# A change to a kernel

A Trainium2 kernel in raw Bass. Each change is traced through the code before it is run; then its result is given, and at the end why.

## The inputs

From the reference program:

~~~python
D_MODEL = 1024
BATCH = 1
SEQ = 1024
DEPTH = 1
CHUNK = 64
Q_BLOCK = 128
EPS = 1e-6
DA_HEADS = 4
DA_HEAD_DIM = 64
DA_V_DIM = 2 * DA_HEAD_DIM
DA_QK = DA_HEADS * 2 * DA_HEAD_DIM
DA_WIDTH = DA_HEADS * DA_V_DIM
GDN_HEADS = 4
GDN_K_DIM = 128
GDN_V_DIM = 128
GDN_QK = GDN_HEADS * GDN_K_DIM
GDN_WIDTH = GDN_HEADS * GDN_V_DIM
CONV_WIDTH = 4
N_BRANCHES = 2
D_IN = 2 * DA_QK + 2 * DA_WIDTH + 2 * GDN_QK + 2 * GDN_WIDTH + 2 * GDN_HEADS + N_BRANCHES * D_MODEL
kernel_name = "hybrid_diffattn_gdn_gated_merge"
_drawn_inputs = setup_inputs
def setup_inputs(seed: int = 0) -> dict:
    key = jax.random.key(seed)
    ks = jax.random.split(key, 16)
    f32 = jnp.float32
    x = jax.random.normal(ks[0], (BATCH, SEQ, D_MODEL), f32)
    norm_w = 1.0 + 0.02 * jax.random.normal(ks[1], (DEPTH, D_MODEL), f32)
    w_in = jax.random.normal(ks[2], (DEPTH, D_MODEL, D_IN), f32) * D_MODEL ** -0.5
    da_q_gain = 1.0 + 0.02 * jax.random.normal(ks[3], (DEPTH, DA_HEAD_DIM), f32)
    da_k_gain = 1.0 + 0.02 * jax.random.normal(ks[4], (DEPTH, DA_HEAD_DIM), f32)
    da_lambda = 0.1 * jax.random.normal(ks[5], (DEPTH, 4, DA_HEAD_DIM), f32)
    da_out_gain = 1.0 + 0.02 * jax.random.normal(ks[6], (DEPTH, DA_V_DIM), f32)
    gdn_conv_w = jax.random.normal(ks[7], (DEPTH, CONV_WIDTH, 2 * GDN_QK + GDN_WIDTH), f32) * CONV_WIDTH ** -0.5
    gdn_a_log = jnp.log(jax.random.uniform(ks[8], (DEPTH, GDN_HEADS), f32, 1.0, 16.0))
    dt = jnp.exp(jax.random.uniform(ks[9], (DEPTH, GDN_HEADS), f32, math.log(1e-3), math.log(1e-1)))
    gdn_dt_bias = dt + jnp.log(-jnp.expm1(-dt))
    gdn_norm_w = 1.0 + 0.02 * jax.random.normal(ks[10], (DEPTH, GDN_V_DIM), f32)
    w_up_da = jax.random.normal(ks[11], (DEPTH, DA_WIDTH, D_MODEL), f32) * DA_WIDTH ** -0.5
    w_up_gdn = jax.random.normal(ks[12], (DEPTH, GDN_WIDTH, D_MODEL), f32) * GDN_WIDTH ** -0.5
    w_out = jax.random.normal(ks[13], (DEPTH, D_MODEL, D_MODEL), f32) * D_MODEL ** -0.5
    return {"x": x, "norm_w": norm_w, "w_in": w_in, "da_q_gain": da_q_gain,
            "da_k_gain": da_k_gain, "da_lambda": da_lambda, "da_out_gain": da_out_gain,
            "gdn_conv_w": gdn_conv_w, "gdn_a_log": gdn_a_log, "gdn_dt_bias": gdn_dt_bias,
            "gdn_norm_w": gdn_norm_w, "w_up_da": w_up_da, "w_up_gdn": w_up_gdn, "w_out": w_out}
def setup_inputs(seed=0):
    import zlib
    import numpy as np
    out = dict(_drawn_inputs(seed))
    spreads = {}
    factors = {'norm_w': 3.653,
     'da_q_gain': 8.0,
     'da_k_gain': 8.0,
     'da_lambda': 3.821,
     'da_out_gain': 8.0,
     'gdn_norm_w': 8.0}
    for name, (base, spread) in spreads.items():
        noise = np.random.default_rng([zlib.crc32(name.encode()), seed]).standard_normal(out[name].shape)
        drawn = base * np.exp(spread * noise) if base else spread * noise
        out[name] = __import__('jax').numpy.asarray(drawn.astype(out[name].dtype))
    for name, factor in factors.items():
        out[name] = (out[name] * factor).astype(out[name].dtype)
    return out
~~~

## The kernel

This version passes the check below. Parts that the changes do not touch are left out, as marked.

~~~python
import math
from contextlib import ExitStack
import concourse.bass as bass
from concourse import mybir
F32 = mybir.dt.float32
F32R = mybir.dt.float32r
ALU = mybir.AluOpType
ACT = mybir.ActivationFunctionType
AX = mybir.AxisListType
P = 128
SEQ, DM = 1024, 1024
NT = SEQ // P
NK = DM // P
HALF = 512
CHUNK = 64
HEADS = 4
HD = 128
SUB = 64
# ... lines 19 to 28 left out
LEVELS = 3
NEG = -1.0e30
class Signal:
    def __init__(self, sem, per=1, lead=0):
        self.sem, self.per, self.lead = sem, per, lead
    def at(self, step, k=None):
        return step * self.per + (self.lead + (self.per if k is None else k))
def hybrid_block(nc, x, norm_w, w_in, da_q_gain, da_k_gain, da_lambda, da_out_gain, conv_w,
                 gdn_a_log, gdn_dt_bias, gdn_norm_w, w_up_da, w_up_gdn, w_out, out):
    ctx = ExitStack()
    with ctx:
        def sig(name, per=1, lead=0):
            return Signal(ctx.enter_context(nc.semaphore(name)), per, lead)
        def sb(scope, name, shape, dt=F32):
            return scope.enter_context(nc.sbuf_tensor(name, shape, dt))
# ... lines 44 to 54 left out
        ident = sb(ctx, "ident", [P, P])
        tri = sb(ctx, "tri", [P, P])
        all_ones = sb(ctx, "all_ones", [P, P])
        vec_rows = sb(ctx, "vec_rows", [64, P])
        vec = sb(ctx, "vec", [P, 64])
        half_conv = sb(ctx, "half_conv", [P, 12, TAPS])
        gain_b = sb(ctx, "gain_b", [P, 1])
        gain_a = sb(ctx, "gain_a", [P, 1])
        gain_qk = sb(ctx, "gain_qk", [P, 1])
        neg_lam = sb(ctx, "neg_lam", [P, 1])
        mask_lhs = sb(ctx, "mask_lhs", [P, P])
        neg_rows = sb(ctx, "neg_rows", [P, CHUNK])
        ones1 = sb(ctx, "ones1", [P, 1])
        token_scalars = sb(ctx, "token_scalars", [P, 8, NT, HEADS])
        a_dt = sb(ctx, "a_dt", [P, 2, HEADS])
        neg_half = sb(ctx, "neg_half", [P, 64])
        lam_rows = sb(ctx, "lam_rows", [P, 4, SUB])
        lam_junk = sb(ctx, "lam_junk", [P, SUB])
        lam_s = sb(ctx, "lam_s", [P, 4])
# ... lines 74 to 84 stand in the diff
        S = sb(scope_ab, "S", [P, HEADS, P])
        masks = sb(scope_ab, "masks", [P, 2, P])
        mask_neg = sb(scope_ab, "mask_neg", [P, P])
        unit = sb(scope_ab, "unit", [P, BLK])
        neg_unit = sb(scope_ab, "neg_unit", [P, 1])
        block_of = sb(scope_ab, "block_of", [P, N_BLK])
        even_odd = sb(scope_ab, "even_odd", [P, 2])
        scope = ExitStack()
        pre = sb(scope, "pre", [P, TAPS - 1 + SEQ])
        acc = sb(scope, "acc", [P, SEQ])
        th = sb(scope, "th", [P, SEQ])
        cw = sb(scope, "cw", [P, TAPS])
        ab_rows = sb(scope, "ab_rows", [8, SEQ])
        ab = sb(scope, "ab", [P, NT, 8])
        qk_st = sb(scope, "qk_st", [P, 2, 8, P])
# ... lines 100 to 105 left out
        scope = ExitStack()
# ... lines 107 to 110 left out
        at = sb(scope, "at", [P, 2, HEADS, P])
# ... lines 112 to 136 left out
        scope = ExitStack()
# ... lines 138 to 144 left out
        k_tok = sb(scope, "k_tok", [P, NT, 2, SUB])
# ... lines 146 to 159 left out
        scope = ExitStack()
# ... lines 161 to 165 left out
        scope = ExitStack()
        x_res = sb(scope, "x_res", [P, NT, DM])
        out_sb = sb(scope, "out_sb", [P, NT, DM])
        scope.close()
        m32 = zv[:, 0:8, :]
        vec_loaded = sig("vec_loaded")
        lam_loaded = sig("lam_loaded")
        ab_loaded = sig("ab_loaded")
        x_loaded = [sig(f"x_loaded{b}", 16) for b in range(NT)]
        consts_ready = sig("consts_ready")
        vec_T = sig("vec_T")
        vec_ready = sig("vec_ready")
        lam_sums = sig("lam_sums")
        lam_exp = sig("lam_exp")
        lam_ready = sig("lam_ready")
        row_sq_dve = sig("row_sq_dve")
# ... lines 182 to 188 stand in the diff
        w_loaded = [sig(f"w_loaded{b}", 16) for b in range(2)]
        w_hi_ready = sig("w_hi_ready")
        w_lo_ready = sig("w_lo_ready", lead=2)
        w_used = sig("w_used", lead=2)
        proj_half0 = sig("proj_half0")
        proj_out = sig("proj_out", 2, lead=2)
        conv_w_ready = sig("conv_w_ready")
        conv_acc = sig("conv_acc", TAPS, lead=TAPS)
        conv_th = sig("conv_th", lead=1)
        conv_done = sig("conv_done", lead=1)
        z_th_ready = sig("z_th_ready")
        z_silu = sig("z_silu", lead=1)
        ab_T = sig("ab_T")
        a2_dve = sig("a2_dve")
        a2_act = sig("a2_act")
# ... lines 204 to 289 left out
        m_hi_ready = sig("m_hi_ready")
        m_lo_ready = sig("m_lo_ready")
        x_res_loaded = sig("x_res_loaded", 16 * NT)
        out_mm = sig("out_mm", NT - 1)
        out_sum = sig("out_sum", NT, lead=NT)
        stored = sig("stored", 16)
        G_AB, G_ZB, G_FILL = 12, 13, 17
        G_QK = G_FILL + 2 * NT - 1
        G_C = G_QK + 2
        LAST_TILES = 3
        G_END = G_C + 4 * (HEADS - 1) + LAST_TILES
        PAIR_D = G_END
        PAIR_E = PAIR_D + NK
        passed = sig("passed")
        def settle(eng):
# ... lines 305 to 311 stand in the diff
        B_AT = {"state": 0, "products": 5, "v_new": 8, "update": 14, "X": 52, "Y4": 57, "X4": 62, "V4": 66, "out": 66,
                "Y5": 70, "X5": 75, "V5": 79, "Y6": 83, "V6": 87}
        def b_place(t, what):
            if t < 0:
                return 0 if what == "products" else B_AT[what] + B_FIRST - B_STEPS
            if t == NT - 1 and what == "out":
                return B_FIRST + t * B_STEPS + B_AT["X"]
            return B_FIRST + t * B_STEPS + B_AT[what]
        def b_events():
            events = []
            for g in range(B_TILES):
                events += [(48 * g + 24, "split", g, 0), (48 * g + 36, "take", g, 0),
                           (48 * g + 48, "take", g, 1), (48 * g + 48, "split", g, 1)]
            return events
        C_START, C_TILE = (24, 16, 8), (6, 5, 4, 3)
# ... lines 327 to 350 left out
        VEC_ROWS = [(0, conv_w[0].rearrange("w (c p) -> (w c) p", p=P)), (48, norm_w[0].rearrange("(k p) -> k p", p=P)),
                    (56, gdn_norm_w), (57, da_out_gain), (58, da_q_gain), (59, da_k_gain)]
# ... lines 353 to 361 left out
        def h_bank(n):
            return n if n < NK else (2 + n - NK if n < NK + 6 else n - NK - 4)
# ... lines 364 to 372 left out
        g_dram_rows = g_dram.ap().rearrange("t h n -> (t h) n")
        gate_b_flat = gate_b[:, :, :].rearrange("p n s -> p (n s)")
        block = ctx.enter_context(nc.Block())
        @block.sync
        def _(sp):
            def load_slab(pair, b, src):
                sp.wait_ge(w_lo_ready.sem, w_lo_ready.at(pair * 2 + (b - 2)))
                settle(sp)
                dst = w_raw[:, b, :]
                if len(src.shape) == 3:
                    dst = dst.rearrange("p (k n) -> p k n", k=src.shape[1])
                sp.dma_start(dst, src).then_inc(w_loaded[b].sem, 16)
            def load_tile(pair, col):
                for b in range(2):
                    load_slab(pair, b, w_in_k[:, 4 * b:4 * b + 4, bass.ds(col, P)])
# ... lines 388 to 398 stand in the diff
            sp.dma_start(a_dt[:, 1, :], gdn_dt_bias.broadcast_to([P, HEADS])).then_inc(ab_loaded.sem, 16)
            with sp.Fori(1, 12) as j:
                load_tile(j, j * P + COL_QB)
            load_tile(G_AB, COL_AB)
            with sp.Fori(0, HEADS) as j:
                load_tile(j + G_ZB, j * P + (COL_QB + 3 * WIDTH))
            def store_gate(t):
                sp.wait_ge(proj_out.sem, proj_out.at(t * 2 + (G_FILL + 1)))
                settle(sp)
                sp.dma_start(gate_dram_flat[bass.ds(t * P, P), :], gate_st[:, :]).then_inc(gate_stored.sem, 16)
            load_tile(G_FILL, COL_VA)
            load_tile(G_FILL + 1, COL_GATE)
            with sp.Fori(1, NT - 1) as t:
                load_tile(t * 2 + G_FILL, t * P + COL_VA)
                store_gate(t - 1)
# ... lines 414 to 418 left out
            with sp.Fori(1, HEADS) as h:
                load_tile(h * 4 + (G_C - 4), h * P + COL_QA)
                load_tile(h * 4 + (G_C - 3), h * P + COL_KA)
                for i in range(2):
                    load_tile(h * 4 + (G_C - 2 + i), h * P + (COL_GATE + DM + (HEADS * i - 1) * P))
            for i in range(2):
                load_tile(G_C + 4 * (HEADS - 1) + i, COL_GATE + DM + (HEADS * i + HEADS - 1) * P)
# ... lines 426 to 429 left out
            def load_gate(j, b):
                sp.wait_ge(gate_stored.sem, gate_stored.at(NT - 2))
                sp.wait_ge(c_y.sem, c_y.at(HEADS * NT - 1))
                sp.wait_ge(d_gated.sem, d_gated.at(j * 2 + (b - 2)))
                settle(sp)
                sp.dma_start(gate_a[:, b, :], gate_dram_flat[bass.ds((j * 2 + b) * P, P), :]).then_inc(gate_loaded[b].sem, 16)
            with sp.Fori(0, NK // 2 - 1) as j:
# ... lines 437 to 442 left out
            for c in range(2):
                for k in range(NK):
                    load_slab(PAIR_E + c * NK // 2 + k // 2, k % 2, w_out_k[:, k, c * HALF:(c + 1) * HALF])
                    for t in {7: [NT - 2, NT - 1]}.get(k, [k - 1] if k else []) if c == 0 else []:
                        sp.wait_ge(w_used.sem, w_used.at(PAIR_E * 2 - 1))
                        sp.wait_ge(d_gated.sem, d_gated.at(NK - 1))
                        sp.dma_start(x_res[:, t, :], x_t[:, t, :]).then_inc(x_res_loaded.sem, 16)
                    if c == 1:
                        sp.wait_ge(out_sum.sem, out_sum.at(0, k + 1))
                        sp.dma_start(out_t[:, k, 0:HALF], out_sb[:, k, 0:HALF]).then_inc(stored.sem, 16)
            for t in range(NT):
                sp.wait_ge(out_sum.sem, out_sum.at(1, t + 1))
                sp.dma_start(out_t[:, t, HALF:DM], out_sb[:, t, HALF:DM]).then_inc(stored.sem, 16)
            sp.wait_ge(stored.sem, stored.at(2 * NT - 1))
        @block.gpsimd
        def _(pool):
            made = [0]
            def link(ins):
                made[0] += 1
                ins.then_inc(consts_ready.sem, 1)
                pool.wait_ge(consts_ready.sem, made[0])
            pool.sem_inc(w_lo_ready.sem, w_lo_ready.lead)
            pool.sem_inc(qk_pow.sem, qk_pow.lead)
            link(pool.memset(ident[:, :], 0.0))
            link(pool.affine_select(out=ident[:, :], in_=ident[:, :], compare_op=ALU.not_equal, fill=1.0,
# ... lines 468 to 478 left out
            assert made[0] == N_CONSTS
# ... lines 480 to 483 left out
            def row_pow(t):
                pool.wait_ge(row_ms_ready.sem, row_ms_ready.at(t))
                pool.tensor_tensor(row_r[:, t:t + 1], row_ms[:, t:t + 1], neg_half[:, 0:1], ALU.pow)\
                    .then_inc(row_r_ready.sem, 1)
# ... lines 488 to 563 left out
                                       neg_half[:, 0:2 * NT], ALU.pow).then_inc(c_r.sem, 1)
                stream("start", 0)
                stream("start", 1)
                for t in range(NT):
                    stream("scores", t)
                    pool.wait_ge(c_oms.sem, c_oms.at(h * NT + t))
                    pool.tensor_tensor(at_s[:, 4:5], at_s[:, 3:4], neg_half[:, 0:1], ALU.pow).then_inc(c_opow.sem, 1)
                    stream("output", t)
            with pool.Fori(0, HEADS - 1) as h:
                head(h, False)
            head(HEADS - 1, True)
            with pool.Fori(0, NK) as p:
                for b in range(2):
                    split_lo(p + (PAIR_D + 1), b)
            with pool.Fori(0, NK - 1) as p:
                for b in range(2):
# ... lines 580 to 589 stand in the diff
            act.sem_inc(c_pT_sb.sem, c_pT_sb.lead)
            act.sem_inc(c_vtok.sem, c_vtok.lead)
            act.sem_inc(st_sq.sem, st_sq.lead)
            def split_hi(pair, b):
                act.wait_ge(w_loaded[b].sem, w_loaded[b].at(pair))
                act.wait_ge(w_used.sem, w_used.at(pair * 2 + (b - 2)))
# ... lines 596 to 632 stand in the diff
            act.activation(lam_s[:, 2:4], lam_s[:, 0:2], ACT.Exp).then_inc(lam_exp.sem, 1)
            def take_bank(dst, g, pair, half, func=ACT.Copy, scale=1.0):
                if half == 0:
                    act.wait_ge(proj_half0.sem, proj_half0.at(g))
                else:
                    act.wait_ge(w_used.sem, w_used.at(pair * 2 + 1))
                n = dst.shape[0]
                settle(act)
                act.activation(dst, PS[0:n, half, :], func, scale=scale).then_inc(proj_out.sem, 1)
            def conv_tile(g):
                split_hi(g + 1, 0)
                act.wait_ge(conv_acc.sem, conv_acc.at(g - 1))
                for half in range(2):
                    at = TAPS - 1 + half * HALF
                    take_bank(pre[:, at:at + HALF], g, g, half)
# ... lines 648 to 660 left out
            act.activation(log1p[:, 2, :, :], log1p[:, 1, :, :], ACT.Exp, scale=-1.0).then_inc(a2_act.sem, 1)
            act.activation(log1p[:, 7, :, :], ab[:, :, HEADS:2 * HEADS], ACT.Exp, scale=-1.0).then_inc(a2_act.sem, 1)
            def z_tile(j):
                split_hi(j + (G_ZB + 1), 0)
                for half in range(2):
# ... lines 666 to 668 left out
                    act.activation(sq8[:, half, :, :].rearrange("p c d -> p (c d)"), banks(2 + 2 * half), ACT.Square)\
# ... lines 670 to 676 left out
                act.activation(th[:, :], zv_flat[:, bass.ds(j * SEQ, SEQ)], ACT.Tanh, scale=0.5).then_inc(z_th_ready.sem, 1)
# ... lines 678 to 712 left out
            def decay_row(t):
# ... lines 714 to 720 left out
                act.activation(egl[:, t % 2, :], qd[:, :, P - 1], ACT.Copy).then_inc(eg_ready.sem, 1)
                if t + 1 < NT:
                    load_grow(t + 1)
            def take_X(t):
                act.wait_ge(x0_T.sem, x0_T.at(t))
                act.activation(X[:, :, :], bank4(2), ACT.Copy).then_inc(x0_ready.sem, 1)
            def take_Y(t, n):
                act.wait_ge(y_mm.sem, y_mm.at(t, n))
                rows = slice(CHUNK, P) if n == LEVELS else slice(0, P)
                act.activation(Y[rows, :], PS[rows, 3, 0:HEADS * CHUNK], ACT.Copy).then_inc(y_ready.sem, 1)
            def take_V(t, n):
                act.wait_ge(v_mm.sem, v_mm.at(t, n))
                level = 3 + n
                act.activation(halves(V[:, :, :], level, 1), halves(bank4(5), level, 1), ACT.Copy).then_inc(v_ready.sem, 1)
            def take_corner(t):
                act.wait_ge(v_mm.sem, v_mm.at(t, LEVELS))
                act.activation(V[0:CHUNK, :, CHUNK:P], PS[0:CHUNK, 4, 0:HEADS * CHUNK].rearrange("p (h n) -> p h n", h=HEADS),
                               ACT.Copy, scale=-1.0).then_inc(v_ready.sem, 1)
            def scaled_k(t):
# ... lines 740 to 742 left out
                for h in range(HEADS):
                    act.activation(k_tail[:, t % 2, h, :], bank4(2)[:, h, :], ACT.Copy, scale=token_scalars[:, 4, t, h:h + 1])\
                        .then_inc(kv_scaled.sem, 1)
            def scaled_v(t):
# ... lines 747 to 751 left out
                for h in range(HEADS):
                    act.activation(v_in[:, h, :], bank4(3)[:, h, :], ACT.Copy, scale=token_scalars[:, 2, t, h:h + 1])\
                        .then_inc(kv_scaled.sem, 1)
            def take_v_new(t):
# ... lines 756 to 758 left out
                act.activation(v_new[:, :, :], bank4(7), ACT.Copy).then_inc(vnew_ready.sem, 1)
            def out_squares(t):
                act.wait_ge(o_mm.sem, o_mm.at(t))
                for h in range(HEADS):
                    if h == 0 and t > 0:
                        act.wait_ge(on_T.sem, on_T.at(t - 1))
                    act.activation(on_b[:, h, :], bank4(6)[:, h, :], ACT.Square, accum_out=o_ss[:, h:h + 1])\
# ... lines 766 to 804 left out
            def head(h, last):
# ... lines 806 to 820 left out
                for s in (1, 0):
                    act.wait_ge(c_kT1.sem, c_kT1.at(h, 2 - s))
                    act.activation(qk_sq[:, s, :], banks(4 - 2 * s), ACT.Square).then_inc(c_sq.sem, 1)
                act.wait_ge(c_z.sem, h + 1)
                settle(act)
                act.activation(z_th[:, :], zv_flat[:, bass.ds(h * SEQ + 8 * SEQ, SEQ)], ACT.Tanh, scale=0.5)\
# ... lines 827 to 830 left out
                act.activation(v_tok[:, :, :].rearrange("p t d -> p (t d)"), banks(6), ACT.Copy).then_inc(c_vtok.sem, 1)
                act.wait_ge(c_kT2.sem, c_kT2.at(h))
                act.activation(k_hi[:, :], banks(2), ACT.Copy, scale=gain_qk[:, 0:1]).then_inc(c_kT.sem, 1)
                def exps(t):
# ... lines 835 to 838 left out
                    for m in range(2):
                        act.activation(prob[:, m, 0:n], banks(2 + 2 * m)[:, 0:n], ACT.Exp, bias=nm[:, m:m + 1],
                                       scale=r_qk[:, 0, t, m:m + 1], accum_out=l_sum[:, m:m + 1]).then_inc(c_p.sem, 1)
                exps(0)
                stream("start", 1)
                for t in range(NT):
# ... lines 845 to 848 left out
                    act.activation(probT[:, 0:t + 1, :].rearrange("p t d -> p (t d)"), banks(6)[:, 0:n], ACT.Copy)\
# ... lines 850 to 854 left out
                    act.activation(o_junk[:, :], PS[:, 6, 0:P], ACT.Square, accum_out=at_s[:, 0:1]).then_inc(c_oss.sem, 1)
# ... lines 856 to 861 left out
            for i, half, k in Y_ORDER:
                toks = slice(half * HALF, (half + 1) * HALF)
                act.activation(y_hi[:, 4 * i + k, toks], zv[:, (8, 0)[i] + k, toks], ACT.Copy).then_inc(yhi_ready.sem, 1)
            def round_m(n):
                act.wait_ge(d_gated.sem, d_gated.at(n))
                settle(act)
                act.activation(h_hi_flat[:, bass.ds(n * SEQ, SEQ)], zv_flat[:, bass.ds(n * SEQ, SEQ)], ACT.Copy, scale=0.5)\
                    .then_inc(m_hi_ready.sem, 1)
            split_hi(PAIR_D + 1, 0)
            split_hi(PAIR_D + 1, 1)
            with act.Fori(1, NK) as n:
                split_hi(n + (PAIR_D + 1), 0)
                round_m(n - 1)
                split_hi(n + (PAIR_D + 1), 1)
            act.wait_ge(d_gated.sem, d_gated.at(NK - 1))
            act.activation(h_hi[:, NK - 1, :], m32[:, NK - 1, :], ACT.Copy, scale=0.5).then_inc(m_hi_ready.sem, 1)
            with act.Fori(0, NK - 1) as p:
                for b in range(2):
                    split_hi(p + (PAIR_E + 1), b)
        @block.tensor
        def _(pe):
            pe.sem_inc(w_used.sem, w_used.lead)
            for s_ in (c_kT1, c_pT, c_o, st_T):
                pe.sem_inc(s_.sem, s_.lead)
# ... lines 886 to 909 stand in the diff
                yield None
                pe.matmul(dst, w, lo, start=False, stop=False)
                yield None
                mm = pe.matmul(dst, lo_w, hi, start=False, stop=last)
                yield mm
            def projection(g, pair, first=False):
                order = [(0, 0), (1, 0), (0, 1), (1, 1)] if first else [(0, 0), (0, 1), (1, 0), (1, 1)]
                for kh, half in order:
                    pe.wait_ge(w_lo_ready.sem, w_lo_ready.at(pair * 2 + kh))
                    if kh == 0:
                        pe.wait_ge(proj_out.sem, proj_out.at(g - 1, half + 1))
                    for k in range(4):
                        if first:
                            pe.wait_ge(h_lo_ready.sem, h_lo_ready.at(half * NK + 4 * kh + k))
                        cols = slice(k * P, (k + 1) * P)
                        toks = slice(half * HALF, (half + 1) * HALF)
                        steps = three_passes(PS[:, half, :], w_hi[:, kh, cols], w_lo[:, kh, cols],
                                             h_hi[:, 4 * kh + k, toks], h_lo[:, 4 * kh + k, toks],
                                             kh == 0 and k == 0, kh == 1 and k == 3)
                        for mm in steps:
                            if mm is not None and k == 3:
                                if half == 1:
                                    mm.then_inc(w_used.sem, 1)
                                elif kh == 1:
                                    mm.then_inc(proj_half0.sem, 1)
                            yield
            def whole(steps):
                for _ in steps:
                    pass
            def take(steps, n):
# ... lines 940 to 954 stand in the diff
                fill = projection(j + G_ZB, j + G_ZB)
                take(fill, 12)
                if between is not None:
                    between()
                take(fill, 14)
                for b in range(2):
                    pe.wait_ge(st_ready.sem, st_ready.at(j * 2 + b))
                    pe.wait_ge(st_sq.sem, st_sq.at(j * 2 + (b - 2)))
                    for c in range(8):
                        last = pe.transpose(PS[:, 2 + 2 * b + c // 4, (c % 4) * P:(c % 4 + 1) * P], qk_st[:, b, c, :], ident[:, :])
                    last.then_inc(st_T.sem, 1)
                    take(fill, 6 if b == 0 else 48)
            def ab_transposes():
                pe.wait_ge(proj_out.sem, proj_out.at(G_AB))
                for t in range(NT):
                    last = pe.transpose(PS[:, 6, t * 8:(t + 1) * 8], ab_rows[:, t * P:(t + 1) * P], ident[0:8, 0:8])
# ... lines 971 to 997 left out
            def products(t):
# ... lines 999 to 1004 left out
                each_head(lambda h: pe.transpose(bank4(2)[:, h, :], k(h), ident[:, :]), kv_T)
                each_head(lambda h: pe.transpose(bank4(3)[:, h, :], v(h), ident[:, :]), kv_T)
# ... lines 1007 to 1029 left out
            def out_transpose(t):
# ... lines 1031 to 1033 left out
                each_head(lambda h: pe.transpose(bank4(7)[:, h, :], on_b[:, h, :], ident[:, :]), on_T)
            def first_X(t):
                pe.wait_ge(v0_ready.sem, v0_ready.at(t))
                pe.wait_ge(kv_scaled.sem, kv_scaled.at(t, HEADS))
                each_head(lambda h: pe.transpose(bank4(2)[:, h, :], V[:, h, :], ident[:, :]), x0_T)
# ... lines 1039 to 1055 left out
            def level_V(t, n):
                pe.wait_ge(x_ready.sem, x_ready.at(t, n))
                each_head(lambda h: pe.transpose(bank4(5)[:, h, :], X[:, h, :], ident[:, :]), v_mm)
# ... lines 1059 to 1104 left out
            def qk_transposes(h):
                pe.wait_ge(c_p.sem, c_p.at(h * NT - 1))
                pe.wait_ge(proj_out.sem, proj_out.at(h * 4 + (G_C - 3)))
                for s in (1, 0):
                    for t in range(NT):
                        mm = pe.transpose(PS[:, 4 - 2 * s + t // 4, (t % 4) * P:(t % 4 + 1) * P],
                                          qk_raw[:, s, t * P:(t + 1) * P], ident[:, :])
                    mm.then_inc(c_kT1.sem, 1)
            def out_transpose(st):
                pe.wait_ge(c_on.sem, c_on.at(st))
                pe.transpose(PS[:, 7, 0:P], on_a[:, :], ident[:, :]).then_inc(c_oT.sem, 1)
            def head(h, last):
# ... lines 1117 to 1120 left out
                for t in range(NT):
                    mm = pe.transpose(PS[:, 6 + t // 4, (t % 4) * P:(t % 4 + 1) * P], v_st[:, t * P:(t + 1) * P], ident[:, :])
                mm.then_inc(c_vT.sem, 1)
                take(fill, start[1])
                pe.wait_ge(c_ktok.sem, c_ktok.at(h))
                for t in range(NT):
                    mm = pe.transpose(PS[:, 2 + t // 4, (t % 4) * P:(t % 4 + 1) * P],
                                      k_tok[:, t, :, :].rearrange("p s d -> p (s d)"), ident[:, :])
                mm.then_inc(c_kT2.sem, 1)
# ... lines 1130 to 1133 left out
                def scores(t):
                    n = (t + 1) * P
                    q_cols = slice(t * P, (t + 1) * P)
                    rows = [slice(m * SUB, (m + 1) * SUB) for m in range(2)]
                    pe.wait_ge(c_p.sem, c_p.at(h * NT + t - 1, 2))
                    for at in range(0, n, HALF):
                        to = min(at + HALF, n)
                        for q, k, first in ((q_hi, k_hi, True), (q_hi, k_lo, False), (q_lo, k_hi, False)):
                            for m in range(2):
                                pe.matmul(PS[:, 2 + 2 * m + at // HALF, 0:to - at], q[rows[m], q_cols], k[rows[m], at:to],
                                          start=first, stop=False, skip_group_check=True)
                    end = (n - 1) % HALF + 1
                    for m in range(2):
                        pe.matmul(PS[:, 2 + 2 * m + (n - 1) // HALF, end - CHUNK:end], mask_lhs[rows[m], :],
                                  neg_rows[rows[m], :], start=False, stop=True, skip_group_check=True)\
                            .then_inc(c_s.sem, 1)
                scores(0)
                for t in range(NT):
# ... lines 1152 to 1163 left out
                    for k in range(t + 1):
                        mm = pe.transpose(PS[:, 6 + k // 4, (k % 4) * P:(k % 4 + 1) * P], prob_c[:, k * P:(k + 1) * P], ident[:, :])
                    mm.then_inc(c_pT.sem, 1)
                    take(fill, tile[2])
                    pe.wait_ge(c_pT_sb.sem, c_pT_sb.at(st))
                    for k in range(t + 1):
                        mm = pe.matmul(PS[:, 6, 0:P], probT[:, k, :], v_tok[:, k, :], start=(k == 0), stop=(k == t))
                    mm.then_inc(c_o.sem, 1)
# ... lines 1172 to 1185 left out
            with pe.Fori(0, NK) as n:
                for i in range(2):
                    pe.wait_ge(w_lo_ready.sem, w_lo_ready.at(n * 2 + (PAIR_D * 2 + i)))
                    for half in range(2):
                        pe.wait_ge(d_gated.sem, d_gated.at(n - 1, 1 + half + 2 * i))
                        for k in range(4):
                            pe.wait_ge(ylo_ready.sem, ylo_ready.at(Y_ORDER.index((i, half, k))))
                            cols, toks = slice(k * P, (k + 1) * P), slice(half * HALF, (half + 1) * HALF)
                            for mm in three_passes(PS[:, 2 + 2 * i + half, :], w_hi[:, i, cols], w_lo[:, i, cols],
                                                   y_hi[:, 4 * i + k, toks], y_lo[:, 4 * i + k, toks], k == 0, k == 3):
                                if mm is not None and k == 3:
                                    mm.then_inc((d_up if half == 0 else w_used).sem, 1)
            pe.wait_ge(proj_out.sem, proj_out.at(G_END - 1))
            with pe.Fori(0, 2) as c:
                for k in range(NK):
# ... lines 1201 to 1204 left out
                    for t in order:
# ... lines 1206 to 1212 left out
                        mm = pe.matmul(PS[:, t, :], h_lo[:, k, toks], w_hi[:, b, :], start=False, stop=(k == NK - 1))
                        if t == order[-1]:
                            mm.then_inc(w_used.sem, 1)
                        elif k == NK - 1:
                            mm.then_inc(out_mm.sem, 1)
        @block.vector
        def _(dve):
            for s_ in (conv_acc, conv_done, z_silu, c_z, c_ms, st_sum, c_pc, c_on, c_y, d_gated, out_sum):
                dve.sem_inc(s_.sem, s_.lead)
            def channel_parameters():
                dve.wait_ge(vec_T.sem, 1)
                dve.tensor_copy(vec[:, 0:60], PS[:, 7, 0:60]).then_inc(vec_ready.sem, 1)
                dve.wait_ge(vec_ready.sem, 1)
                dve.tensor_scalar(half_conv[:, :, :].rearrange("p c w -> p w c"),
                                  vec[:, 0:48].rearrange("p (w c) -> p w c", c=12), 0.5, None, ALU.mult).then_inc(vec_ready.sem, 1)
                dve.tensor_scalar(gain_b[:, :], vec[:, 56:57], 0.5, None, ALU.mult).then_inc(vec_ready.sem, 1)
                dve.tensor_scalar(gain_a[:, :], vec[:, 57:58], 0.5 * (1.0 - LAMBDA_INIT), None, ALU.mult).then_inc(vec_ready.sem, 1)
                dve.scalar_tensor_tensor(out=gain_qk[:, :], in0=vec[:, 58:59], scalar=SUB ** -0.5, in1=vec[:, 59:60],
                                         op0=ALU.mult, op1=ALU.mult).then_inc(vec_ready.sem, 1)
            def square_rows(t):
# ... lines 1233 to 1244 stand in the diff
                dve.wait_ge(h_hi_ready.sem, h_hi_ready.at(n))
                dve.scalar_tensor_tensor(out=h_lo[:, k, toks], in0=PS[:, h_bank(n), :], scalar=vec[:, 48 + k:49 + k],
                                         in1=h_hi[:, k, toks].bitcast(F32), op0=ALU.mult, op1=ALU.subtract)\
# ... lines 1248 to 1268 stand in the diff
                    dve.wait_ge(lam_sums.sem, 1)
                dve.tensor_tensor_reduce(lam_junk[:, :], lam_rows[:, 2 * i, :], lam_rows[:, 2 * i + 1, :], 1.0, 0.0,
                                         ALU.mult, ALU.add, lam_s[:, i:i + 1]).then_inc(lam_sums.sem, 1)
            dve.wait_ge(lam_exp.sem, 1)
            dve.tensor_tensor(neg_lam[:, :], lam_s[:, 3:4], lam_s[:, 2:3], ALU.subtract).then_inc(lam_ready.sem, 1)
            dve.wait_ge(lam_ready.sem, 1)
            dve.tensor_scalar(neg_lam[:, :], neg_lam[:, :], -LAMBDA_INIT, None, ALU.add).then_inc(lam_ready.sem, 1)
            dve.wait_ge(consts_ready.sem, N_CONSTS)
            dve.reduce_sum(unit[:, :], ident[:, :].rearrange("p (b i) -> p i b", i=BLK), AX.X).then_inc(units_ready.sem, 1)
            dve.reduce_sum(block_of[:, :], ident[:, :].rearrange("p (b i) -> p b i", i=BLK), AX.X).then_inc(units_ready.sem, 1)
            dve.tensor_scalar(mask_neg[:, :], tri[:, :], -1.0, -NEG, ALU.add, ALU.mult).then_inc(units_ready.sem, 1)
            dve.wait_ge(units_ready.sem, 3)
            dve.tensor_scalar(neg_unit[:, :], unit[:, 0:1], -1.0, None, ALU.mult).then_inc(units_ready.sem, 1)
            dve.reduce_sum(even_odd[:, :], block_of[:, :].rearrange("p (q e) -> p e q", e=2), AX.X).then_inc(units_ready.sem, 1)
            dve.wait_ge(h_lo_ready.sem, h_lo_ready.at(2 * NK - 1))
            dve.memset(pre[:, 0:TAPS - 1], 0.0).then_inc(pre_zero.sem, 1)
            dve.wait_ge(pre_zero.sem, 1)
            dve.wait_ge(vec_ready.sem, 5)
            with dve.Fori(0, 12) as c:
# ... lines 1288 to 1292 left out
                for tap in range(TAPS):
                    src = pre[:, tap:tap + SEQ]
                    if tap == 0:
                        ins = dve.tensor_scalar(acc[:, :], src, cw[:, 0:1], None, ALU.mult)
                    else:
                        dve.wait_ge(conv_acc.sem, conv_acc.at(c, tap))
                        ins = dve.scalar_tensor_tensor(out=acc[:, :], in0=src, scalar=cw[:, tap:tap + 1], in1=acc[:, :],
                                                       op0=ALU.mult, op1=ALU.add)
                    ins.then_inc(conv_acc.sem, 1)
                dve.wait_ge(conv_th.sem, conv_th.at(c))
                dve.scalar_tensor_tensor(out=conv_flat[:, bass.ds(c * SEQ, SEQ)], in0=th[:, :], scalar=1.0, in1=acc[:, :],
                                         op0=ALU.add, op1=ALU.mult).then_inc(conv_done.sem, 1)
# ... lines 1305 to 1309 left out
            def z_tile(j):
                for b in range(2):
# ... lines 1312 to 1316 left out
                    dve.tensor_scalar(qk_ms[:, b, :], qk_ms[:, b, :], EPS, None, ALU.add).then_inc(st_sum.sem, 1)
                dve.wait_ge(z_th_ready.sem, z_th_ready.at(j))
                z = zv_flat[:, bass.ds(j * SEQ, SEQ)]
                dve.scalar_tensor_tensor(out=z, in0=th[:, :], scalar=1.0, in1=z, op0=ALU.add, op1=ALU.mult)\
# ... lines 1321 to 1335 left out
            link(dve.tensor_tensor(L[0], ab[:, :, 0:HEADS], bc(a_dt[:, 1, :]), ALU.add))
# ... lines 1337 to 1340 left out
            link(dve.tensor_scalar(L[3], L[2], 2.0, None, ALU.add))
# ... lines 1342 to 1344 left out
            link(dve.tensor_scalar(L[5], L[4], 2.0 / 15, 2.0 / 13, ALU.mult, ALU.add))
            for n in (11, 9, 7, 5, 3, 1):
                link(dve.tensor_tensor(L[5], L[5], L[4], ALU.mult))
                link(dve.tensor_scalar(L[5], L[5], 2.0 / n, None, ALU.add))
            link(dve.tensor_tensor(L[5], L[5], L[3], ALU.mult))
            link(dve.scalar_tensor_tensor(out=L[5], in0=L[0], scalar=0.0, in1=L[5], op0=ALU.max, op1=ALU.add))
            link(dve.scalar_tensor_tensor(out=T[6], in0=L[5], scalar=-1.0, in1=bc(a_dt[:, 0, :]), op0=ALU.mult, op1=ALU.mult))
            assert done[0] == A2_G, done[0]
            link(dve.tensor_scalar(L[6], L[7], 1.0, None, ALU.add))
# ... lines 1354 to 1386 left out
            def rest(t):
                dve.wait_ge(kv_scaled.sem, kv_scaled.at(t))
                dve.wait_ge(ks_mm.sem, ks_mm.at(t))
                for h in range(HEADS):
                    dve.scalar_tensor_tensor(out=r_in[:, h, :], in0=bank4(7)[:, h, :], scalar=scalar(3, t, h), in1=v_in[:, h, :],
                                             op0=ALU.mult, op1=ALU.add).then_inc(r_ready.sem, 1)
# ... lines 1393 to 1395 left out
            def triangles(t):
# ... lines 1397 to 1408 left out
                dve.scalar_tensor_tensor(out=u_diag[:, :, :], in0=u_quad[:, :, BLK:2 * BLK], scalar=even_odd[:, 1:2],
                                         in1=u_diag[:, :, :], op0=ALU.mult, op1=ALU.add).then_inc(u_diag_ready.sem, 1)
# ... lines 1411 to 1417 left out
            def first_column(t):
# ... lines 1419 to 1422 left out
                dve.scalar_tensor_tensor(out=v_diag[:, :, 1:BLK], in0=u_rows[0][:, :, :], scalar=neg_unit[:, 0:1],
                                         in1=unit[:, 1:BLK].unsqueeze(1).broadcast_to([P, HEADS, BLK - 1]),
                                         op0=ALU.mult, op1=ALU.add).then_inc(v_diag_ready.sem, 1)
# ... lines 1426 to 1441 left out
            def carried(t):
                dve.wait_ge(s_mm.sem, s_mm.at(t))
                if t > 0:
                    dve.wait_ge(sg_ready.sem, sg_ready.at(t))
                    dve.tensor_tensor(S[:, :, :], Sg[:, :, :], bank4(7), ALU.add).then_inc(s_ready.sem, 1)
                else:
                    dve.tensor_copy(S[:, :, :], bank4(7)).then_inc(s_ready.sem, 1)
            def out_mean(t):
# ... lines 1450 to 1455 left out
                dve.tensor_scalar(o_ms[:, :], o_ms[:, :], 1.0 / HD, EPS, ALU.mult, ALU.add).then_inc(o_ms_ready.sem, 1)
# ... lines 1457 to 1501 left out
            def head(h):
# ... lines 1503 to 1507 left out
                for s in (1, 0):
                    dve.wait_ge(c_sq.sem, c_sq.at(h, 2 - s))
                    ms = r_ms[:, s, :, :].rearrange("p t s -> p (t s)")
                    dve.reduce_sum(ms, qk_sq[:, s, :].rearrange("p (n d) -> p n d", d=SUB), AX.X).then_inc(c_ms.sem, 1)
                    dve.wait_ge(c_ms.sem, c_ms.at(h, 3 - 2 * s))
                    dve.tensor_scalar(ms, ms, 1.0 / SUB, EPS, ALU.mult, ALU.add).then_inc(c_ms.sem, 1)
                dve.wait_ge(c_r.sem, c_r.at(h, 1))
                dve.wait_ge(c_kT1.sem, c_kT1.at(h))
                dve.tensor_tensor(k_tok[:, :, :, :], banks(2).rearrange("p (t s d) -> p t s d", s=2, d=SUB),
                                  r_qk[:, 1, :, :].unsqueeze(3).broadcast_to([P, NT, 2, SUB]), ALU.mult)\
# ... lines 1518 to 1520 left out
                dve.scalar_tensor_tensor(out=z, in0=z_th[:, :], scalar=1.0, in1=z, op0=ALU.add, op1=ALU.mult)\
# ... lines 1522 to 1536 left out
                def combine(t):
# ... lines 1538 to 1549 left out
                    dve.scalar_tensor_tensor(out=prob_c[:, 0:n], in0=prob[:, 1, 0:n], scalar=at_s[:, 8:9],
                                             in1=prob[:, 0, 0:n], op0=ALU.mult, op1=ALU.add).then_inc(c_pc.sem, 1)
                maxima(0)
                combine(0)
                for t in range(NT):
# ... lines 1555 to 1561 left out
                    dve.tensor_scalar(at_s[:, 3:4], at_s[:, 2:3], EPS, None, ALU.add).then_inc(c_oms.sem, 1)
# ... lines 1563 to 1588 left out
            def merge(n, gates_b):
# ... lines 1590 to 1592 left out
                for i, g in enumerate((g_a, g_b)):
                    if i == 0 and n < NK - 1:
                        dve.wait_ge(gate_loaded[n % 2].sem, gate_loaded[n % 2].at(n // 2))
                    for half in range(2):
# ... lines 1597 to 1600 left out
                        dve.scalar_tensor_tensor(out=g[half], in0=g[half], scalar=1.0, in1=PS[:, 2 + 2 * i + half, :],
                                                 op0=ALU.add, op1=ALU.mult).then_inc(d_gated.sem, 1)
                    if i == 0 and n > 0:
                        m_rest(n - 1)
                for half in range(2):
                    dve.wait_ge(d_gated.sem, d_gated.at(n, 3 + half))
                    dve.tensor_tensor(zv_flat[:, bass.ds(n * SEQ + half * HALF, HALF)], g_a[half], g_b[half], ALU.add)\
# ... lines 1608 to 1612 left out
            for c in range(2):
                for t in range(NT):
# ... lines 1615 to 1619 left out
                    dve.tensor_tensor(out_sb[:, t, cols], PS[:, t, :], x_res[:, t, cols], ALU.add).then_inc(out_sum.sem, 1)
_INS = ["x", "norm_w", "w_in", "da_q_gain", "da_k_gain", "da_lambda", "da_out_gain", "gdn_conv_w",
        "gdn_a_log", "gdn_dt_bias", "gdn_norm_w", "w_up_da", "w_up_gdn", "w_out"]
def kernel(**inputs):
# ... lines 1624 to 1628 left out
    for name in _INS:
        a = _np.ascontiguousarray(inputs[name])
        arrays[f"in_{name}"] = a
        args.append(nc.dram_tensor(f"in_{name}", a.shape, F32, kind="ExternalInput").ap())
    args.append(nc.dram_tensor("out_0", (1, SEQ, DM), F32, kind="ExternalOutput").ap())
# ... lines 1634 to 1636 left out
~~~

## The check

Each version is built for the chip and then run in the instruction-level simulator with its race detector on. The run must end, and the outputs must be finite and agree with the reference within bounds. A version can fail by a data race, a semaphore race, a deadlock, NaN or inf, wrong values, a read of memory that it has not written, or a refusal by the build. The simulator fills memory that was never written with NaN and refuses most reads of bytes that still belong to an earlier tile.

## Change 1, to the kernel above

~~~diff
--- before.py
+++ after.py
@@ -74,11 +74,11 @@
         PS = ctx.enter_context(nc.psum_tensor("PS", [P, 8, HALF], F32))
         scope = ExitStack()
         x_in = sb(scope, "x_in", [P, NT, DM])
-        diag_r = sb(scope, "diag_r", [P, NT, P])
         row_sq = sb(scope, "row_sq", [P, NT])
         row_ms = sb(scope, "row_ms", [P, NT])
         row_r = sb(scope, "row_r", [P, NT])
         sq_junk = sb(scope, "sq_junk", [P, 2, DM])
+        act_junk = sb(scope, "act_junk", [P, 1])
         scope.close()
         scope_ab = ExitStack()
         conv_out = sb(scope_ab, "conv_out", [P, 12, SEQ])
@@ -182,7 +182,9 @@
         row_sq_act = sig("row_sq_act")
         row_ms_ready = sig("row_ms_ready")
         row_r_ready = sig("row_r_ready")
-        diag_ready = sig("diag_ready")
+        x_scaled = sig("x_scaled")
+        table_ready = sig("table_ready")
+        norm_loaded = sig("norm_loaded")
         xT_ready = sig("xT_ready")
         h_hi_ready = sig("h_hi_ready")
         h_lo_ready = sig("h_lo_ready")
@@ -305,7 +307,7 @@
             eng.sem_inc(passed.sem, 1)
         A2_ABS, A2_G, A2_DECAY, A2_ALL = 4, 24, 28, 34
         N_CONSTS, N_UNITS = 11, 5
-        WARM = 10
+        WARM = 14
         Y_ORDER = [(i, half, k) for i in range(2) for half in range(2) for k in range(4)]
         B_TILES = 2 * NT + 1
         B_FIRST, B_STEPS = 122, 90
@@ -388,11 +390,17 @@
             sp.sem_inc(gate_stored.sem, gate_stored.lead)
             def load_x(t):
                 sp.dma_start(x_in[:, t, :], x_rows[t * P:(t + 1) * P, :]).then_inc(x_loaded[t].sem, 16)
+            def load_vec(row, col, src):
+                sp.dma_start(vec_rows[row:row + src.shape[0], col:col + src.shape[1]], src).then_inc(vec_loaded.sem, 16)
             for t in range(NT // 2):
                 load_x(t)
             load_tile(0, COL_QB)
             for t in range(NT // 2, NT):
                 load_x(t)
+            for row, rows in VEC_ROWS:
+                load_vec(row, 0, rows)
+            for row, rows in ((58, da_q_gain), (59, da_k_gain)):
+                load_vec(row, SUB, rows)
             sp.dma_start(lam_rows[:, :, :].rearrange("p a b -> p (a b)"),
                           da_lambda.rearrange("o a b -> o (a b)").broadcast_to([P, 4 * SUB])).then_inc(lam_loaded.sem, 16)
             sp.dma_start(a_dt[:, 0, :], gdn_a_log.broadcast_to([P, HEADS])).then_inc(ab_loaded.sem, 16)
@@ -580,10 +588,9 @@
                     split_lo(p + (PAIR_E + 1), b)
         @block.scalar
         def _(act):
-            for row, src in VEC_ROWS:
-                act.dma_start(vec_rows[row:row + src.shape[0], 0:src.shape[1]], src).then_inc(vec_loaded.sem, 16)
-            for row, src in ((58, da_q_gain), (59, da_k_gain)):
-                act.dma_start(vec_rows[row:row + 1, SUB:P], src).then_inc(vec_loaded.sem, 16)
+            act.dma_start(vec[:, 48:56], norm_w[0].rearrange("(k p) -> p k", p=P), allow_slow_non_contiguous=True).then_inc(norm_loaded.sem, 16)
+            act.wait_ge(consts_ready.sem, 2)
+            act.activation(act_junk[:, :], ident[:, 0:1], ACT.Square).then_inc(table_ready.sem, 1)
             act.sem_inc(proj_out.sem, proj_out.lead)
             act.sem_inc(conv_th.sem, conv_th.lead)
             act.sem_inc(c_p.sem, c_p.lead)
@@ -596,37 +603,26 @@
                 act.activation(w_hi[:, b, :], w_raw[:, b, :], ACT.Copy).then_inc(w_hi_ready.sem, 1)
             def square_rows(t):
                 act.wait_ge(x_loaded[t].sem, x_loaded[t].at(0))
-                act.activation(sq_junk[:, 1, :], x_in[:, t, :], ACT.Square, accum_out=row_sq[:, t:t + 1])\
+                act.activation(sq_junk[:, t % 2, :], x_in[:, t, :], ACT.Square, accum_out=row_sq[:, t:t + 1])\
                     .then_inc(row_sq_act.sem, 1)
-                act.wait_ge(row_sq_act.sem, row_sq_act.at(t // 2))
-            def diagonal(t):
-                act.wait_ge(row_r_ready.sem, row_r_ready.at(t))
-                act.activation(diag_r[:, t, :], ident[:, :], ACT.Copy, scale=row_r[:, t:t + 1]).then_inc(diag_ready.sem, 1)
             def round_h(n):
                 half, k = n // NK, n % NK
                 act.wait_ge(xT_ready.sem, xT_ready.at(n))
                 if n == 0:
-                    act.wait_ge(vec_ready.sem, 1)
+                    act.wait_ge(norm_loaded.sem, 16)
                 act.activation(h_hi[:, k, half * HALF:(half + 1) * HALF], PS[:, h_bank(n), :], ACT.Copy,
                                scale=vec[:, 48 + k:49 + k]).then_inc(h_hi_ready.sem, 1)
-            square_rows(1)
-            diagonal(0)
-            diagonal(1)
-            square_rows(3)
-            diagonal(2)
-            diagonal(3)
+            for t in range(1, NT // 2):
+                if t == 3:
+                    act.wait_ge(row_sq_act.sem, row_sq_act.at(0))
+                square_rows(t)
             for b in range(2):
                 split_hi(0, b)
-            square_rows(5)
-            for n in range(NK):
-                round_h(n)
-                if n == 1:
-                    square_rows(7)
-                    diagonal(4)
-                    diagonal(5)
-                if n == 2:
-                    diagonal(6)
-                    diagonal(7)
+            for t in range(NT // 2, NT):
+                act.wait_ge(row_sq_act.sem, row_sq_act.at(t - 3))
+                square_rows(t)
+                round_h(2 * (t - NT // 2))
+                round_h(2 * (t - NT // 2) + 1)
             for n in range(NK, 2 * NK):
                 round_h(n)
             act.wait_ge(lam_sums.sem, 2)
@@ -886,24 +882,21 @@
             pe.wait_ge(consts_ready.sem, 2)
             for n in range(WARM):
                 pe.matmul(PS[:, n % 2, 0:P], ident[:, :], ident[:, :], start=True, stop=True)
-            def scaled_transpose(t, n):
+            def transpose_x(t, n):
                 half, k = n // NK, n % NK
-                return pe.matmul(PS[:, h_bank(n), (t % 4) * P:(t % 4 + 1) * P], x_in[:, t, k * P:(k + 1) * P],
-                                 diag_r[:, t, :], start=True, stop=True)
+                return pe.transpose(PS[:, h_bank(n), (t % 4) * P:(t % 4 + 1) * P], x_in[:, t, k * P:(k + 1) * P], ident[:, :])
             def first_half():
                 for t in range(NT // 2):
-                    pe.wait_ge(diag_ready.sem, diag_ready.at(t))
-                    if t == 0:
-                        pe.wait_ge(vec_ready.sem, 1)
+                    pe.wait_ge(x_scaled.sem, x_scaled.at(t))
                     for k in range(NK):
-                        mm = scaled_transpose(t, k)
+                        mm = transpose_x(t, k)
                         if t == NT // 2 - 1:
                             mm.then_inc(xT_ready.sem, 1)
             def second_half(k):
-                pe.wait_ge(diag_ready.sem, diag_ready.at(NT - 1))
+                pe.wait_ge(x_scaled.sem, x_scaled.at(NT - 1))
                 pe.wait_ge(h_lo_ready.sem, h_lo_ready.at(k + 2))
                 for t in range(NT // 2, NT):
-                    mm = scaled_transpose(t, NK + k)
+                    mm = transpose_x(t, NK + k)
                 mm.then_inc(xT_ready.sem, 1)
             def three_passes(dst, w, lo_w, hi, lo, first, last):
                 pe.matmul(dst, w, hi, start=first, stop=False)
@@ -940,15 +933,16 @@
                 for _ in range(n):
                     next(steps, None)
             first_tile = projection(0, 0, first=True)
-            pe.wait_ge(vec_loaded.sem, 16 * (len(VEC_ROWS) + 2))
-            pe.transpose(PS[:, 7, 0:60], vec_rows[0:60, :], ident[0:60, 0:60]).then_inc(vec_T.sem, 1)
-            pe.wait_ge(consts_ready.sem, N_CONSTS)
             first_half()
             take(first_tile, 6)
             for k in range(NK):
                 take(first_tile, 3)
                 second_half(k)
             whole(first_tile)
+            pe.wait_ge(consts_ready.sem, N_CONSTS)
+            pe.wait_ge(vec_loaded.sem, 16 * (len(VEC_ROWS) + 2))
+            pe.wait_ge(h_lo_ready.sem, h_lo_ready.at(2 * NK - 1))
+            pe.transpose(PS[:, 7, 0:60], vec_rows[0:60, :], ident[0:60, 0:60]).then_inc(vec_T.sem, 1)
             with pe.Fori(1, G_ZB) as g:
                 whole(projection(g, g))
             def z_tile(j, between=None):
@@ -1233,12 +1227,15 @@
                 dve.wait_ge(x_loaded[t].sem, x_loaded[t].at(0))
                 dve.tensor_tensor_reduce(sq_junk[:, 0, :], x_in[:, t, :], x_in[:, t, :], 1.0, 0.0, ALU.mult, ALU.add,
                                          row_sq[:, t:t + 1]).then_inc(row_sq_dve.sem, 1)
-                dve.wait_ge(row_sq_dve.sem, row_sq_dve.at(t // 2))
+                dve.wait_ge(row_sq_dve.sem, row_sq_dve.at(0))
             def mean_square(t):
-                if t % 2:
-                    dve.wait_ge(row_sq_act.sem, row_sq_act.at(t // 2))
+                if t > 0:
+                    dve.wait_ge(row_sq_act.sem, row_sq_act.at(t - 1))
                 dve.tensor_scalar(row_ms[:, t:t + 1], row_sq[:, t:t + 1], 1.0 / DM, EPS, ALU.mult, ALU.add)\
                     .then_inc(row_ms_ready.sem, 1)
+            def scale_rows(t):
+                dve.wait_ge(row_r_ready.sem, row_r_ready.at(t))
+                dve.tensor_scalar(x_in[:, t, :], x_in[:, t, :], row_r[:, t:t + 1], None, ALU.mult).then_inc(x_scaled.sem, 1)
             def rest_of_h(n):
                 half, k = n // NK, n % NK
                 toks = slice(half * HALF, (half + 1) * HALF)
@@ -1248,21 +1245,18 @@
                     .then_inc(h_lo_ready.sem, 1)
             square_rows(0)
             mean_square(0)
+            for t in range(NT // 2):
+                scale_rows(t)
+                mean_square(t + 1)
+            for n in range(NK):
+                rest_of_h(n)
+                if n % 2 == 0:
+                    scale_rows(NT // 2 + n // 2)
+                    if n < 6:
+                        mean_square(NT // 2 + 1 + n // 2)
+            for n in range(NK, 2 * NK):
+                rest_of_h(n)
             channel_parameters()
-            mean_square(1)
-            square_rows(2)
-            mean_square(2)
-            mean_square(3)
-            square_rows(4)
-            mean_square(4)
-            mean_square(5)
-            rest_of_h(0)
-            rest_of_h(1)
-            square_rows(6)
-            mean_square(6)
-            mean_square(7)
-            for n in range(2, 2 * NK):
-                rest_of_h(n)
             dve.wait_ge(lam_loaded.sem, 16)
             for i in range(2):
                 if i:
~~~

### Trace

1. The hunks, in order.
- Allocation: `diag_r` goes. `act_junk` [P,1] joins the first `scope`, whose bytes `scope_ab` reuses after `scope.close()`.
- Signals: `diag_ready` becomes `x_scaled`, `table_ready` and `norm_loaded`.
- `WARM` goes from 10 to 14 (banks 0 and 1).
- Sync queue: the ten `vec_rows` loads move here from the ACT queue.
- Scalar head: a DMA writes `vec[:, 48:56]`, and a Square writes `act_junk`.
- Scalar body: squares for t = 1..7 into `sq_junk[:, t % 2, :]`; the diagonals go; `round_h(0)` waits on `norm_loaded`.
- Tensor: true transposes of `x_in` with `ident`, gated by `x_scaled`; the vec transpose (bank 7) moves after the first tile.
- Vector: `square_rows` only for t = 0, `scale_rows` in place on `x_in`, `channel_parameters` last.

2. Space and reuse. `diag_r` gave 8*128*4 = 4096 bytes per partition and `act_junk` takes 4, so space shrinks. The first scope now ends at 32768 + 96 + 8192 + 4 = 41060 bytes, against 12*4096 = 49152 for `conv_out` if that starts at the same place. The conv writes come after DVE has waited for `h_lo_ready.at(2 * NK - 1)` and for all seven `row_sq_act` increments. Nobody waits on `table_ready`, but its Square sits ahead of those squares on ACT, a strict FIFO by the Trainium skill's PSUM page.

3. The norm weights. Does `round_h(0)` read loaded values? The DMA adds 16 to `norm_loaded`, and `act.wait_ge(norm_loaded.sem, 16)` needs all of it. `rearrange("(k p) -> p k", p=P)` puts element k*128+p at partition p, column k, the same layout the transpose of rows 48..55 gives. DVE's `rest_of_h(n)` waits for `h_hi_ready.at(n)`, so it follows the load. Later `tensor_copy(vec[:, 0:60], ...)` overwrites those columns; it waits for `vec_T`, and PE issues that transpose only after `h_lo_ready` reaches 16, when all readers are done.

4. Bank 7. `h_bank(7)` is 7 and `h_bank(13)` is 2+13-8 = 7. The vec transpose writes bank 7 after `h_lo_ready` is 16, so `round_h(13)` and `rest_of_h(13)` have finished with it. That also replaces the removed `vec_ready` wait at t = 0. WARM matmuls and the following transposes into banks 0 and 1 are all on PE, whose matmuls complete in order.

5. In-place scaling. `scale_rows(t)` overwrites `x_in[:, t, :]`, which ACT's square also reads. For t = 3: `mean_square(3)` waits `row_sq_act.at(2)` = 3, that is squares 1, 2 and 3; then row_ms, `row_pow(3)`, `row_r_ready`, then the scale. For t = 0 DVE itself waited on `row_sq_dve.at(0)`. PE reads after `x_scaled.at(t)`. Each chain holds.

6. Deadlock. `first_half` needs `x_scaled` = 4. DVE reaches `scale_rows(3)` after `mean_square(3)`, which needs ACT's square 3, before any `round_h`. `mean_square(4)` needs square 4, which follows `split_hi(0, b)` and its weight load; neither depends on PE's transposes. `second_half(0)` waits for `x_scaled` = 8: `scale_rows(7)` comes after `rest_of_h(6)`, which needs only `xT_ready` 1..8 from the first half. The order of Pool's `row_pow` calls against `split_lo` is in left-out lines; no cycle appears in the printed ones.

7. The scratch slots. Within ACT, square 3 writes slot 1 after square 1 wrote it, covered by `row_sq_act.at(0)` = 1. Square 4 writes slot 0 after square 2: `row_sq_act.at(1)` = 2. Square 5 follows square 3 with `at(2)` = 3. Square 7 has `at(4)` = 5, square 5 done. So ACT against itself is ordered.

8. But who else writes slot 0? DVE still runs
`dve.tensor_tensor_reduce(sq_junk[:, 0, :], x_in[:, t, :], ...)` for t = 0. The old ACT code kept to `sq_junk[:, 1, :]`, so the engines had a slot each. Now ACT's `square_rows(2)` writes `sq_junk[:, 2 % 2, :]`, the same 4096 bytes per partition. Is there an order between them?

9. ACT's waits before square 2: `consts_ready` 2 (Pool), `x_loaded[1]`, `x_loaded[2]`. None comes from DVE; the printed `sem_inc` calls do not wait. `row_sq_dve` is waited on by DVE only in the printed lines. The other way round, DVE before its reduce waits only for `x_loaded[0]`; it reaches `row_sq_act` first in `mean_square(1)`, after the reduce. The loads of rows 0, 1 and 2 signal separate semaphores, and row 2 landing does not show that the reduce has finished. Nothing orders the two writes. Nobody reads the junk, so values stay right, yet two engines write the same SBUF bytes unordered.

10. Does square 4 have the same fault? It follows square 2 and waits for `row_sq_act` 2, and no wait of ACT up to it comes from DVE. Row 0's reduce is ordered before it only through `mean_square(0)`, the scale and PE, which ACT first meets at `round_h(0)`, after square 4. So square 4 races as well. Square 6 follows `round_h(0)`, and is ordered.

11. Other operands: `tensor_scalar` with a [P,1] fp32 pointer scalar in SBUF is legal, transposes are fp32 into fp32 PSUM, and the ten vec loads match `16 * (len(VEC_ROWS) + 2)`.

12. Weighing. Values, waits and reuse hold in the printed lines. The missing order on `sq_junk[:, 0, :]` between DVE's row 0 and ACT's row 2 holds on every schedule and arises at the very start. The forecast is a data race reported on that slot, write against write.

Verdict before the run: it fails with a data race (chance of passing: 6 in 100).

### Result

The version failed with a data race.

~~~text
RaceCondition: Single-core race (core 0)
WRITE(sq_junk) without proper synchronization with prior op WRITE(sq_junk) which is DVE instruction #1, but this WRITE is only synchronized with DVE instructions through #0.
Prior Instruction I-5954 : DVE TENSOR_TENSOR_REDUCE wait:S[x_loaded0]>=16 out=[dt.float32@sq_junk_set:[[2048, 128], [1, 1024]], dt.float32@row_sq_set:[[8, 128], [1, 1]]] in=[dt.float32@x_in_set:[[8192, 128], [1, 1024]], dt.float32@x_in_set:[[8192, 128], [1, 1024]], 0, 1] isa_opcode=174 verify=True op_name=TENSOR_TENSOR_REDUCE rd1_en=True subdim=0 shape=CustomDveShape.TTSS imm2=0.0 row=1 perf_max=0 stateful=False 
Current Instruction I-1061 : ACT Activation wait:S[x_loaded2]>=16 out=[dt.float32@sq_junk_set:[[2048, 128], [1, 1024]], dt.float32@row_sq_set+2:[[8, 128], [1, 1]]] in=[dt.float32@x_in_set+2048:[[8192, 128], [1, 1024]], 0, 1, 0] func=ActivationFunctionType.Square  update:S[row_sq_act]++1
~~~

## Trying a fix

Steps 8 to 10 found it: the prior WRITE(sq_junk) is DVE's row 0 reduce, the current one ACT's Square behind `x_loaded2`. ACT must wait for `row_sq_dve` to reach 1 before square 2, which also covers squares 4 and 6 and costs no bytes.

~~~diff
--- before.py
+++ after.py
@@ -614,4 +614,6 @@
                                scale=vec[:, 48 + k:49 + k]).then_inc(h_hi_ready.sem, 1)
             for t in range(1, NT // 2):
+                if t == 2:
+                    act.wait_ge(row_sq_dve.sem, row_sq_dve.at(0))
                 if t == 3:
                     act.wait_ge(row_sq_act.sem, row_sq_act.at(0))
~~~

The reduce is the only instruction that increments `row_sq_dve`, and DVE holds it only for `x_loaded[0]`, so the new wait for 1 adds no cycle. ACT then writes slot 0 after the reduce has completed. Counts and space stay as they were. The remaining risk is a fault hidden behind this early stop, in the left-out Pool order or in a later reader of `vec`; the printed chains show none, so a pass is likely. Chance of passing: 85 in 100.

The patched version passed the check.

The run confirms that the wait for `row_sq_dve` orders the two writes, and that no hidden fault stops this version in the simulator; it was not run on a chip. The patch cures the fault and gives up the overlap of square 2 with the reduce. "ACT must wait" is too strong: ACT back on `sq_junk[:, 1, :]`, each square waiting for the one before it, would also do. Square 6 already had its order.

## Why change 1 failed

The rule is the checker's: two engines' writes to the same bytes need an order between them. That engines run independently unless a semaphore orders them comes from the Trainium skill's architecture page. In the passing kernel ScalarE kept to `sq_junk[:, 1, :]` and VectorE to slot 0.

On a chip the printed code shows no reader of `sq_junk`. The sums go to separate columns, `row_sq[:, 0:1]` and `row_sq[:, 2:3]`, so either order of the two writes leaves the same result. Only the checker objects; not run on a chip.

The trace in hindsight. Steps 8 and 9 decided it, and they hold: the shared slot, and no wait on ScalarE for VectorE's reduce.

Recounted: 8*128*4 = 4096 for `diag_r`, and 32768 + 96 + 8192 + 4 = 41060 for the first scope; `row_sq_act.at(t - 3)` gives 2, 3, 4, 5 for t = 4 to 7. All agree. Steps 1 and 11 are false in one count: they speak of ten `vec_rows` loads, but `VEC_ROWS` has six entries and two more loads follow, so there are eight, which do match `16 * (len(VEC_ROWS) + 2)` = 128. The slip does not touch the verdict.

Step 2 rested on an assumed start of `conv_out`, and step 6 on left-out Pool lines. The patched version's pass settles both doubts for the simulator, as far as the check reaches. Step 10's second race, square 4 on slot 0, is not in the message, which names one pair; in the patched version square 4 comes after square 2's wait on the same queue, so the one wait orders it too.

To carry over. When a change lets an engine write bytes that another engine also writes, as by rotating through scratch slots that were split between the two, list every writer of those bytes and find the wait or chain of waits that orders them, even if nobody reads them. Where there is none, add one or give each engine its own bytes.
